# A change to a kernel

A Trainium2 kernel in raw Bass. Each change is traced through the code before it is run; then its result is given, and at the end why.

## The inputs

From the reference program:

~~~python
D_MODEL = 1024
BATCH = 1
SEQ = 1024
DEPTH = 1
DEC_BATCH = 8
DEC_SEQ = 16
PAST_LEN = 128
CHUNK = 64
Q_BLOCK = 128
HEAD_DIM = 64
SB_HEADS = 8
FOX_HEADS = 8
SB_WIDTH = SB_HEADS * HEAD_DIM
FOX_WIDTH = FOX_HEADS * HEAD_DIM
IN_WIDTH = 3 * SB_WIDTH + 3 * FOX_WIDTH + FOX_HEADS
N_GROUPS = 4
EXPERTS_PER_GROUP = 4
N_EXPERTS = N_GROUPS * EXPERTS_PER_GROUP
TOP_K = 2
EXPERT_HIDDEN = 256
N_MOD = 6
RMS_EPS = 1e-6
kernel_name = 'stickbreak_fox_hmoe_stream_step'
_drawn_inputs = setup_inputs
def setup_inputs(seed: int = 0) -> dict:
    key = jax.random.key(seed)
    ks = jax.random.split(key, 32)
    f32 = jnp.float32
    def nrm(k, shape, scale):
        return jax.random.normal(k, shape, f32) * scale
    d = D_MODEL
    return {
        'x_prompt': nrm(ks[0], (BATCH, SEQ, d), 1.0),
        'x_sample': nrm(ks[1], (DEC_BATCH, DEC_SEQ, d), 1.0),
        'cache_sb_k': nrm(ks[2], (DEPTH, DEC_BATCH, SB_HEADS, PAST_LEN, HEAD_DIM), 1.0),
        'cache_sb_v': nrm(ks[3], (DEPTH, DEC_BATCH, SB_HEADS, PAST_LEN, HEAD_DIM), 1.0),
        'cache_fox_k': nrm(ks[4], (DEPTH, DEC_BATCH, FOX_HEADS, PAST_LEN, HEAD_DIM), 1.0),
        'cache_fox_v': nrm(ks[5], (DEPTH, DEC_BATCH, FOX_HEADS, PAST_LEN, HEAD_DIM), 1.0),
        'cache_fox_logf': jax.nn.log_sigmoid(2.0 + nrm(ks[6], (DEPTH, DEC_BATCH, FOX_HEADS, PAST_LEN), 1.0)),
        'c_prompt': nrm(ks[7], (BATCH, d), 1.0),
        'c_sample': nrm(ks[8], (DEC_BATCH, d), 1.0),
        'w_ada': nrm(ks[9], (DEPTH, d, N_MOD * d), d ** -0.5),
        'b_ada': nrm(ks[10], (DEPTH, N_MOD * d), 0.01),
        'g_mix': 1.0 + nrm(ks[11], (DEPTH, d), 0.02),
        'w_in': nrm(ks[12], (DEPTH, d, IN_WIDTH), d ** -0.5),
        'b_f': 2.0 + nrm(ks[13], (DEPTH, FOX_HEADS), 0.1),
        'w_ba': nrm(ks[14], (DEPTH, SB_WIDTH, d), SB_WIDTH ** -0.5),
        'w_bb': nrm(ks[15], (DEPTH, FOX_WIDTH, d), FOX_WIDTH ** -0.5),
        'w_gate': nrm(ks[16], (DEPTH, d, 2 * d), d ** -0.5),
        'b_gate': nrm(ks[17], (DEPTH, 2 * d), 0.01),
        'w_out': nrm(ks[18], (DEPTH, d, d), d ** -0.5),
        'g_moe': 1.0 + nrm(ks[19], (DEPTH, d), 0.02),
        'w_rg': nrm(ks[20], (DEPTH, d, N_GROUPS), d ** -0.5),
        'b_rg': nrm(ks[21], (DEPTH, N_GROUPS), 0.01),
        'w_re': nrm(ks[22], (DEPTH, d, N_EXPERTS), d ** -0.5),
        'b_re': nrm(ks[23], (DEPTH, N_EXPERTS), 0.01),
        'w1': nrm(ks[24], (DEPTH, N_EXPERTS, d, EXPERT_HIDDEN), d ** -0.5),
        'w3': nrm(ks[25], (DEPTH, N_EXPERTS, d, EXPERT_HIDDEN), d ** -0.5),
        'w2': nrm(ks[26], (DEPTH, N_EXPERTS, EXPERT_HIDDEN, d), EXPERT_HIDDEN ** -0.5),
        'g_final': 1.0 + nrm(ks[27], (d,), 0.02),
    }
def setup_inputs(seed=0):
    import zlib
    import numpy as np
    out = dict(_drawn_inputs(seed))
    spreads = {}
    factors = {'b_gate': 22.662,
     'b_rg': 55.438,
     'b_re': 60.634,
     'g_final': 30.141,
     'g_mix': 2.779,
     'cache_fox_logf': 2.843,
     'g_moe': 3.749}
    for name, (base, spread) in spreads.items():
        noise = np.random.default_rng([zlib.crc32(name.encode()), seed]).standard_normal(out[name].shape)
        drawn = base * np.exp(spread * noise) if base else spread * noise
        out[name] = __import__('jax').numpy.asarray(drawn.astype(out[name].dtype))
    for name, factor in factors.items():
        out[name] = (out[name] * factor).astype(out[name].dtype)
    return out
~~~

## The kernel

This version passes the check below. Parts that the changes do not touch are left out, as marked.

~~~python
import concourse.bass as bass
from concourse import mybir
from contextlib import ExitStack
F32 = mybir.dt.float32
F32R = mybir.dt.float32r
BF16 = mybir.dt.bfloat16
I32 = mybir.dt.int32
ACT = mybir.ActivationFunctionType
ALU = mybir.AluOpType
AX = mybir.AxisListType.X
P = 128
D = 1024
KD = D // P
SEQ = 1024
NB, NQ, PAST = 8, 16, 128
T = SEQ + NB * NQ
TT = T // P
CH = 384
NC = T // CH
HD, H = 64, 8
PAIRS = H // 2
PASTS = NB * PAST
SB_Q, SB_K, SB_V = 0, 512, 1024
FX_Q, FX_K, FX_V, FX_F = 1536, 2048, 2560, 3072
NG, EG, NE, EH = 4, 4, 16, 256
SLOT_TILES = 33
MASKED = -1.0e30
EARLY = 1
LO = 32
EPS = 1e-6
class Count:
    def __init__(self, sem, base=0):
        self.sem, self.base, self.n = sem, base, 0
    def inc(self, ins):
        ins.then_inc(self.sem, 1)
        self.n += 1
        return self.value()
    def value(self):
        return self.base + self.n
    def then_wait(self, eng, ins):
        eng.wait_ge(self.sem, self.inc(ins))
def program(nc, x_prompt, x_sample, cache_sb_k, cache_sb_v, cache_fox_k, cache_fox_v, cache_fox_logf,
# ... lines 43 to 45 left out
    scratch = lambda name, shape, dt=F32: nc.dram_tensor(name, shape, dt, kind="Internal").ap()
    ada_d = scratch("ada_d", (6, NB + 1, D))
# ... lines 48 to 56 left out
    def holder(ctx, stage, also=()):
# ... lines 58 to 61 left out
        def sem(name):
            taken.append(nc.alloc_semaphore(f"{stage}_{name}"))
            return taken[-1]
        if stage != "all":
            ctx.callback(give_back)
        sb = lambda name, shape, dt=F32: ctx.enter_context(nc.sbuf_tensor(f"{stage}_{name}", shape, dt))
        return sb, sem
    with top:
        sb, sem = holder(top, "all")
        ident = sb("ident", [P, P])
        identb = sb("identb", [P, P], BF16)
        eps = sb("eps", [P, 1])
        vecT = sb("vecT", [P, 2 * KD])
        slots = sb("slots", [P, 3 * SLOT_TILES])
# ... lines 76 to 89 stand in the diff
                raw = [sb(f"raw{j}", [P, 2, 512]) for j in range(RING)]
# ... lines 91 to 109 stand in the diff
                squared, rooted, inverted, scaled, turned, x_act, x_dve, late_step, late_ready, done_act, done_dve, hi_ready, lo_ready = (
                    sem("squared"), sem("rooted"), sem("inverted"), sem("scaled"), sem("turned"), sem("x_act"), sem("x_dve"), sem("late_step"),
                    sem("late_ready"), sem("done_act"), sem("done_dve"), sem("hi_ready"), sem("lo_ready"))
                block = ctx.enter_context(nc.Block())
                w_ada_v = w_ada[0].rearrange("(k p) n -> p k n", p=P)
                w_v = w_in[0].rearrange("(k p) n -> p k n", p=P)
# ... lines 116 to 124 stand in the diff
                def wait_raw(eng, n):
                    before = [16 if m in at_v else 32 for m in range(n % RING, n + 1, RING)]
                    eng.wait_ge(raw_in[n % RING], sum(before))
                @block.sync
                def _(sp):
# ... lines 130 to 157 left out
                    sp.dma_start(vrow[2 * KD:4 * KD, :], b_ada[0, 0:2 * D].rearrange("(a n) -> a n", n=P)).then_inc(small_in, 16)
                    sp.dma_start(vrow[4 * KD:NV, :], g_mix[0].rearrange("(a n) -> a n", n=P)).then_inc(small_in, 16)
                    for t in range(2, KD):
                        load_x(t)
                        if t % 2 == 1:
# ... lines 163 to 169 stand in the diff
                @block.gpsimd
                def _(pool):
                    step = Count(consts)
                    step.inc(pool.memset(ident[:], 0.0))
                    step.then_wait(pool, pool.memset(eps[:], EPS))
                    step.then_wait(pool, pool.affine_select(out=ident[:], in_=ident[:], compare_op=ALU.not_equal, fill=1.0, base=0,
# ... lines 176 to 183 stand in the diff
                    pe.wait_ge(c_ready, 1)
                    for k in range(KD):
                        m = pe.transpose(G[:, 4, k * 16:k * 16 + NR], csig[:, k * P:(k + 1) * P], ident[0:NR, 0:NR])
                    m.then_inc(c_turned, 1)
                    pe.wait_ge(small_in, 48)
                    pe.transpose(G[:, 5, 0:NV], vrow[:, :], ident[0:NV, 0:NV]).then_inc(vec_turned, 1)
# ... lines 190 to 202 left out
                    def turn_ada(n):
                        pe.wait_ge(ada_row, n + 1)
                        pe.transpose(TB[:, n % 2, P:2 * P], ada[n % 2][:], ident[:]).then_inc(ada_turned, 1)
                    def turn_x(t):
                        pe.wait_ge(scaled, t + 1)
                        if t >= 2:
                            pe.wait_ge(x_dve if on_dve(t - 2) else x_act, n_dve[t - 1] if on_dve(t - 2) else t - 1 - n_dve[t - 1])
                        for k in range(KD):
# ... lines 211 to 225 stand in the diff
                            for q, (a, w) in enumerate(((hhi, wvhi), (hhi, wvlo), (hlo, wvhi))):
                                m = pe.matmul(G[:, i, :], a[:, k, i * P:(i + 1) * P], w[:, k, :], start=k == 0 and q == 0, stop=k == KD - 1 and q == 2)
# ... lines 228 to 234 left out
                            turn_ada(0)
# ... lines 236 to 243 stand in the diff
                        if k == 2:
# ... lines 245 to 251 left out
                    pe.wait_ge(v_done, 1)
# ... lines 253 to 259 stand in the diff
                    act.activation(csig, crow, ACT.Sigmoid).then_inc(c_sig, 1)
                    def root(t):
                        act.wait_ge(x_in[t], 16)
                        act.activation(hlo[:, 0, 0:D], xrow[t % NX][:], ACT.Square, accum_out=ss[:, t:t + 1]).then_inc(squared, 1)
                        act.wait_ge(squared, t + 1)
                        act.activation(ss[:, t:t + 1], ss[:, t:t + 1], ACT.Sqrt, bias=eps[:, 0:1], scale=1.0 / D).then_inc(rooted, 1)
# ... lines 266 to 277 left out
                    def apply(k):
                        act.wait_ge(ada_ready, k // 2 + 1)
                        act.activation(xT[:, k, 0:SEQ], xT[:, k, 0:SEQ], ACT.Identity, bias=adaT[:, 0, k, 0:1], scale=adaT[:, 1, k, 0:1]).then_inc(done_act, 1)
                    def high(k):
                        act.wait_ge(done_dve if k % 2 else done_act, k // 2 + 1)
                        act.wait_ge(late_ready, k // 2 + 1)
                        act.activation(hhi[:, k, :], xT[:, k, :], ACT.Copy).then_inc(hi_ready, 1)
                    act.wait_ge(consts, CONSTS)
# ... lines 286 to 300 stand in the diff
                    all_turned(act)
# ... lines 302 to 305 left out
                    for k in range(2, KD, 2):
# ... lines 307 to 312 left out
                        else:
# ... lines 314 to 322 stand in the diff
                    dve.wait_ge(c_sig, 1)
                    dve.tensor_tensor(csig, csig, crow, ALU.mult).then_inc(c_ready, 1)
                    def finish(n):
                        dve.wait_ge(ada_turned, n + 1)
                        of = lambda b: b.rearrange("p (r k) -> p r k", r=2)[:, :, 2 * n:2 * n + 2].unsqueeze(3).to_broadcast([P, 2, 2, NR])
                        src = TB[:, n % 2, P:2 * P].rearrange("p (r k n) -> p r k n", r=2, n=LO)[:, :, :, 0:NR]
# ... lines 329 to 352 left out
                    def low(k):
                        dve.wait_ge(hi_ready, k + 1)
                        dve.tensor_tensor(hlo[:, k, :], xT[:, k, :], hhi[:, k, :].bitcast(F32), ALU.subtract).then_inc(lo_ready, 1)
                    def low_v(c):
                        dve.wait_ge(v_hi, c + 1)
                        dve.tensor_tensor(wvlo[:, 2 * c:2 * c + 2, :], raw[at_v[c] % RING][:], wvhi[:, 2 * c:2 * c + 2, :].bitcast(F32), ALU.subtract).then_inc(v_lo, 1)
# ... lines 359 to 367 stand in the diff
                            dve.wait_ge(vec_ready, 2)
                        if t >= 2:
                            take_x(t - 2)
# ... lines 371 to 378 stand in the diff
                    apply(1)
# ... lines 380 to 382 left out
                    for n in range(1, NQT):
# ... lines 384 to 386 left out
                        low(2 * n)
# ... lines 388 to 396 stand in the diff
                right = lambda name, shape, dt=F32: ctx.enter_context(nc.sbuf_tensor(f"proj_{name}", shape, dt, side="right"))
                wraw = [right(f"wraw{j}", [P, KD, P]) for j in range(3)]
                whi = [right(f"whi{j}", [P, KD, P], F32R) for j in range(2)]
                wlo = [right(f"wlo{j}", [P, KD, P], F32R) for j in range(2)]
                cache = [right(f"cache{j}", [P, NB, P]) for j in range(2)]
                past = [right("past0", [P, PASTS]), sb("past1", [P, PASTS])]
                qrow = [right(f"qrow{j}", [P, T]) for j in range(2)]
                full = [sb(f"full{j}", [P, T]) for j in range(2)]
                tok = [sb(f"tok{j}", [P, 3 * 512]) for j in range(2)]
                F = sb("F", [H, SEQ + PASTS + P])
                zero = sb("zero", [H, 1])
                e, cl = full[1][0:H, :], cache[0][0:H].rearrange("h b n -> h (b n)")
                NR = NB + 1
                w_in_ = [sem(f"w_in{j}") for j in range(3)]
# ... lines 411 to 417 stand in the diff
                t_out = [sem(f"t_out{j}") for j in range(2)]
# ... lines 419 to 425 stand in the diff
                wg_v = w_gate[0].rearrange("(k p) n -> p k n", p=P)
                qk = lambda p: [("q", 0, p), ("k", 0, p), ("q", 1, p), ("k", 1, p)]
                units = ([("v", 0, c) for c in range(3)] + qk(0) + [("v", 1, c) for c in range(3)] +
                         qk(1) + qk(2) + qk(3) +
                         [x for c in range(KD) for x in ((("g", 2 * c), ("g", 2 * c + 1)) + ((("a", 2 + c // 2, c % 2),) if c < 6 else ()))])
                NU = len(units)
                FIRST_COL = 3
                chunks, splits, need, ring = [], [[] for _ in range(NU + 1)], [0] * NU, {}
                wa_v = w_ada[0].rearrange("(k p) n -> p k n", p=P)
                def wide_chunk(src, col, c, last_use):
                    return (src[:, 2 * c:2 * c + 2, col:col + 512], wvhi[:, 2 * c:2 * c + 2, :].rearrange("p k n -> p (k n)"),
                            wvlo[:, 2 * c:2 * c + 2, :].rearrange("p k n -> p (k n)"), last_use)
                def add(step, chunk):
                    splits[step].append(len(chunks))
                    chunks.append(chunk)
                def add_col(step, u):
# ... lines 442 to 447 left out
                    last_use = max([v for v in ring if ring[v] == m % 2], default=None)
                    ring[u] = m % 2
                    add(step, (src, whi[m % 2][:], wlo[m % 2][:], last_use))
                    need[u] = len(chunks)
                for u in range(1, NU):
                    if units[u][0] not in "va":
                        add_col(u, u)
                    if FIRST_COL + 1 <= u < FIRST_COL + 5:
                        add(u, wide_chunk(w_v, FX_V, u - FIRST_COL - 1, FIRST_COL - 1))
# ... lines 457 to 470 stand in the diff
                act_n, dve_n, k_n, g_n, t_n, a_n = inv("vqkg"), inv("a"), inv("k"), inv("g"), inv("vk"), inv("a")
                q_n = inv("q")
                scale_of = lambda kind: (-1.0 if kind[1] else 1.0) * HD ** -0.5
# ... lines 474 to 486 stand in the diff
                @block.sync
                def _(sp):
                    def load(c):
                        if c >= 3:
                            sp.wait_ge(w_lo, c - 2)
                        src, hi, _, _ = chunks[c]
# ... lines 493 to 515 left out
                    def store(u):
# ... lines 517 to 533 left out
                        elif kind[0] == "q":
                            j = (q_n[u] - 1) % 2
                            sp.wait_ge(ev_act, act_n[u])
                            sp.dma_start(qk_d[qk_row(kind)], qrow[j][:]).then_inc(q_out[j], 16)
                        elif kind[0] == "k":
                            j = (k_n[u] - 1) % 2
                            sp.wait_ge(ev_act, act_n[u])
                            sp.dma_start(qk_d[qk_row(kind)], full[j][:]).then_inc(k_out[j], 16)
# ... lines 542 to 548 stand in the diff
                            if u == NU - 1:
                                sp.dma_start(gate_d[kind[1]], last_gate[:]).then_inc(last_out, 16)
                            else:
                                sp.dma_start(gate_d[kind[1]], full[j][:]).then_inc(g_out[j], 16)
                    def store_k(u):
                        kind = units[u]
                        f, p = kind[1:]
# ... lines 556 to 580 stand in the diff
                        load(c)
                    for u in range(NU + 2):
                        if u < NU:
                            for c in range(n_split[u - 1] + 3 if u else 3, min(n_split[u] + 3, NCH)):
                                load(c)
                            if units[u][0] == "g" and g_n[u] == 1:
# ... lines 587 to 592 left out
                        if 1 <= u <= NU:
                            c = cache_at(u - 1)
                            if c is not None:
                                store_cache(c)
                                if c + 2 < 8:
                                    load_cache(c + 2)
# ... lines 599 to 610 stand in the diff
                        sp.wait_ge(t_out[j], t_before[j][-1])
# ... lines 612 to 638 stand in the diff
                        if need[u]:
                            pe.wait_ge(w_lo, need[u])
                        if u >= 2:
# ... lines 642 to 647 stand in the diff
                                    t = 3 * kind[2] + i
                                    for q, (a, w) in enumerate(((hhi, wvhi), (hhi, wvlo), (hlo, wvhi))):
# ... lines 650 to 671 stand in the diff
                    def high(c):
                        _, hi, _, last_use = chunks[c]
                        act.wait_ge(w_in_[c % 3], 16 * (c // 3 + 1))
                        if last_use is not None:
                            act.wait_ge(prod_done, last_use)
                        src = wraw[c % 3][:]
                        if len(hi.shape) == 2:
                            src = src.rearrange("p k n -> p (k n)")
                        act.activation(hi, src, ACT.Copy).then_inc(w_hi, 1)
                    for u in range(NU):
# ... lines 682 to 699 left out
                        elif kind[0] == "q":
# ... lines 701 to 703 left out
                            act.activation(three(qrow[n % 2]), src, ACT.Copy, scale=scale_of(kind)).then_inc(ev_act, 1)
                        elif kind[0] == "k":
                            m = k_n[u] - 1
# ... lines 707 to 720 stand in the diff
                            act.activation(three(last_gate if u == NU - 1 else full[j]), src, ACT.Sigmoid, bias=vecT[:, kind[1]:kind[1] + 1]).then_inc(ev_act, 1)
                @block.vector
                def _(dve):
                    def low(c):
                        _, hi, lo, last_use = chunks[c]
                        dve.wait_ge(w_hi, c + 1)
                        if last_use is not None:
                            dve.wait_ge(prod_done, last_use)
                        src = wraw[c % 3][:]
                        if len(hi.shape) == 2:
# ... lines 731 to 736 stand in the diff
                        dve.scalar_tensor_tensor(z[:], z[:], 0.0, e, ALU.min, ALU.subtract).then_inc(logf_ready, 1)
                        dve.wait_ge(logf_ready, 1)
                        dve.wait_ge(cl_in, 16)
                        none = lambda n: zero[:, 0:1].to_broadcast([H, n])
                        step.inc(dve.tensor_tensor_scan(F[:, 0:SEQ], z[:, 0:SEQ], none(SEQ), 0.0, ALU.add, ALU.add))
                        for b in range(NB):
# ... lines 743 to 750 left out
                    for u in range(NU):
                        kind = units[u]
                        if u + 1 < NU:
# ... lines 754 to 757 left out
                        if u and units[u - 1][0] == "k":
# ... lines 759 to 787 stand in the diff
            with ctx:
                sb, sem = holder(ctx, "items", (first_in, last_out))
# ... lines 790 to 976 left out
                    def turn(n, chunks=range(4)):
                        if fox(n):
                            pe.wait_ge(fox_ready, n_fx(n + 1))
                        else:
                            pe.wait_ge(sb_ready, n + 1)
                        squares = [(b, e) for b in range(nblocks(n)) for e in both]
                        for c in chunks:
                            if c >= uses[n + 1] - uses[n]:
                                continue
                            x = uses[n] + c
                            if x >= 2:
                                pe.wait_ge(t_taken, x - 1)
                            for i, (b, e) in enumerate(squares[4 * c:4 * c + 4]):
                                m = pe.transpose(TB[:, x % 2, i * P:(i + 1) * P], S[n % (AHEAD + 1)][:, e, b * P:(b + 1) * P], ident[:])
                            m.then_inc(turned, 1)
# ... lines 992 to 1351 left out
                bias = sb("bias", [P, NG + NE])
# ... lines 1353 to 1523 left out
                    def turn(t):
                        if t < TT - 1:
                            pe.wait_ge(h2_ready, t + 1)
                        else:
                            pe.wait_ge(half_turn, 1)
                        if t:
                            pe.wait_ge(h2T_ready, t)
                        for k in range(KD):
                            if t == TT - 1 and k == 4:
                                pe.wait_ge(h2_ready, TT)
                            m = pe.transpose(G[:, 4 + k // 4, (k % 4) * P:(k % 4 + 1) * P], h2[t % 2][:, k * P:(k + 1) * P], ident[:])
                        m.then_inc(h2_turned, 1)
# ... lines 1536 to 2139 left out
        first_in, last_out = nc.alloc_semaphore("first_in"), nc.alloc_semaphore("last_out")
        with nc.sbuf_tensor("wide", [P, 2, KD, D], F32R, side="right") as wide:
            whi, wlo = wide[:, 0], wide[:, 1]
        with nc.sbuf_tensor("last_gate", [P, T], F32, side="right") as last_gate:
# ... lines 2144 to 2154 stand in the diff
        share = slots[:, 2 * SLOT_TILES:3 * SLOT_TILES]
        with nc.sbuf_tensor("yhi", [P, KD, T], F32R, side="right") as yhi, nc.sbuf_tensor("ylo", [P, KD, T], F32R, side="right") as ylo, \
                nc.sbuf_tensor("q_place", [P, 3, T], F32, side="right") as q_place, \
                nc.sbuf_tensor("early_raw", [P, 2, 4, P], F32, side="right") as early_raw, \
                nc.sbuf_tensor("early_hi", [P, 2, 4, P], F32R, side="right") as early_hi, \
                nc.sbuf_tensor("early_lo", [P, 2, 4, P], F32R, side="right") as early_lo:
# ... lines 2161 to 2163 left out
            with nc.sbuf_tensor("spent", [P, (KD + 2) * D], F32) as spent:
# ... lines 2165 to 2168 left out
        with nc.sbuf_tensor("plain", [P, 2, KD, D], F32, side="right") as plain:
# ... lines 2170 to 2194 left out
~~~

## The check

Each version is built for the chip and then run in the instruction-level simulator with its race detector on. The run must end, and the outputs must be finite and agree with the reference within bounds. A version can fail by a data race, a semaphore race, a deadlock, NaN or inf, wrong values, a read of memory that it has not written, or a refusal by the build. The simulator fills memory that was never written with NaN and refuses most reads of bytes that still belong to an earlier tile. The race detector takes semaphore waits and drains, with what follows from them, as order. Queue order serves between TensorE's matmuls and transposes, except in the row-tile case below; on another engine it does not order a compute instruction's write after an earlier compute instruction's read, whatever the distance. It also counts as data races, when nothing orders them, two engines on one PSUM bank and 32-partition quadrant, reads included; two matmuls from different row tiles of one tiling mode into one bank and quadrant; and two Pool instructions in which different Q7 cores both read or both write the same 16 partitions, the cores being counted from each operand's start partition. A wait on an engine's compute instruction covers its earlier compute instructions. Most reads of SBUF or PSUM bytes last written under another tensor's name are refused, padding included.

## Change 1, to the kernel above

~~~diff
--- before.py
+++ after.py
@@ -76,14 +76,14 @@
         cT = slots[:, 0:KD * (NB + 1)].rearrange("p (k n) -> p k n", n=NB + 1)
         G = top.enter_context(nc.psum_tensor("G", [P, 6, 512], F32))
         TB = top.enter_context(nc.psum_tensor("TB", [P, 2, 512], F32))
-        def stage_pre(hhi, hlo, both, wvhi, wvlo, z):
+        def stage_pre(hhi, hlo, wvhi, wvlo, z):
             ctx = ExitStack()
             with ctx:
                 sb, sem = holder(ctx, "pre")
                 NR = NB + 1
                 NX = 6
-                W = LO + NR
                 NQT = 4
+                FS = T // 4
                 RING = 8
                 xrow = [sb(f"xrow{j}", [P, D]) for j in range(NX)]
                 xT = sb("xT", [P, KD, T])
@@ -91,19 +91,17 @@
                 c32 = sb("c32", [P, KD, LO])
                 ada = [sb(f"ada{j}", [P, P]) for j in range(2)]
                 fraw = sb("fraw", [P, KD, H])
-                fw = sb("fw", [P, KD, LO + H], F32R)
                 adaT = sb("adaT", [P, 2, KD, NR])
                 NV = 2 * KD + 2 * KD + KD
                 crow, csig, vrow = xT[0:NR, 0, 0:D], xT[0:NR, 1, 0:D], xT[0:NV, 2, 0:P]
                 vec = sb("vec", [P, 3 * KD])
-                bf = sb("bf", [H, 1])
+                bf = sb("bf", [P, 1])
                 ss = sb("ss", [P, TT])
                 c_in, small_in, bf_in, f_in = sem("c_in"), sem("small_in"), sem("bf_in"), sem("f_in")
                 x_in = [sem(f"x_in{t}") for t in range(TT)]
                 raw_in = [sem(f"raw_in{j}") for j in range(RING)]
-                consts, c_sig, c_ready, c_turned, c_placed, both_hi = (
-                    sem("consts"), sem("c_sig"), sem("c_ready"), sem("c_turned"), sem("c_placed"), sem("both_hi"))
-                f_hi, f_lo, f_done, z_act, vec_turned, vec_ready = sem("f_hi"), sem("f_lo"), sem("f_done"), sem("z_act"), sem("vec_turned"), sem("vec_ready")
+                consts, c_sig, c_ready, c_turned, c_placed = sem("consts"), sem("c_sig"), sem("c_ready"), sem("c_turned"), sem("c_placed")
+                f_done, vec_turned, vec_ready = sem("f_done"), sem("vec_turned"), sem("vec_ready")
                 v_hi, v_lo, v_done, chunk_done, ada_row, ada_turned, ada_step, ada_ready = (
                     sem("v_hi"), sem("v_lo"), sem("v_done"), sem("chunk_done"), sem("ada_row"), sem("ada_turned"),
                     sem("ada_step"), sem("ada_ready"))
@@ -116,9 +114,11 @@
                 w_mod = w_ada[0, :, 0:2 * D].rearrange("(k p) (r n) -> p k r n", p=P, r=2)
                 at_w = [c + c // 4 for c in range(16)]
                 at_v = [5 * c + 4 for c in range(4)]
-                CONSTS = 2 + 1 + 1 + 3
+                CONSTS = 2 + 1 + 1 + 1
                 on_dve = lambda t: t % 2 == 1
                 n_dve = [sum(1 for i in range(t) if on_dve(i)) for t in range(TT + 1)]
+                def forget_strip(j):
+                    return G[LO * j:LO * j + H, 3, 0:FS]
                 def all_turned(eng):
                     eng.wait_ge(x_act, TT - n_dve[TT])
                     eng.wait_ge(x_dve, n_dve[TT])
@@ -163,7 +163,8 @@
                             load(t // 2)
                     load_x(TT - 1)
                     load(4)
-                    sp.dma_start(bf[:], b_f.rearrange("a h -> h a")).then_inc(bf_in, 16)
+                    for j in range(4):
+                        sp.dma_start(bf[LO * j:LO * j + H, :], b_f.rearrange("a h -> h a")).then_inc(bf_in, 16)
                     sp.dma_start(fraw[:], w_v[:, :, FX_F:FX_F + H]).then_inc(f_in, 16)
                     for n in range(5, 20):
                         load(n)
@@ -176,8 +177,6 @@
                                                             pattern=[[-1, P]], channel_multiplier=1))
                     step.inc(pool.tensor_copy(identb[:], ident[:]))
                     step.inc(pool.memset(c32[:], 0.0))
-                    step.inc(pool.memset(both[:].bitcast(F32), 0.0))
-                    step.then_wait(pool, pool.memset(fw[:].bitcast(F32), 0.0))
                 @block.tensor
                 def _(pe):
                     pe.wait_ge(consts, CONSTS)
@@ -211,15 +210,15 @@
                             m = pe.transpose(G[:, 2 * (t % 2) + k // 4, (k % 4) * P:(k % 4 + 1) * P], xrow[t % NX][:, k * P:(k + 1) * P], ident[:])
                         m.then_inc(turned, 1)
                     def forget_part(k):
-                        pe.wait_ge(hi_ready, k + 1)
-                        pe.wait_ge(lo_ready, k + 1)
-                        for q, a in enumerate((hhi, hlo)):
-                            for c in range(NC):
-                                m = pe.matmul(G[0:LO + H, 3 + c, 0:CH], fw[:, k, :], a[:, k, c * CH:(c + 1) * CH],
-                                              start=k == 0 and q == 0, stop=k == KD - 1 and q == 1)
+                        pe.wait_ge(done_dve if k % 2 else done_act, k // 2 + 1)
+                        pe.wait_ge(late_ready, k // 2 + 1)
+                        for j in range(4):
+                            m = pe.matmul(forget_strip(j), fraw[:, k, :], xT[:, k, j * FS:(j + 1) * FS], start=k == 0, stop=k == KD - 1)
                         if k == KD - 1:
                             m.then_inc(f_done, 1)
                     def value_part(k):
+                        pe.wait_ge(hi_ready, k + 1)
+                        pe.wait_ge(lo_ready, k + 1)
                         if k % 2 == 0:
                             pe.wait_ge(v_lo, k // 2 + 1)
                         for i in range(3):
@@ -236,8 +235,7 @@
                     for c in range(4, 8):
                         products(c)
                     turn_ada(1)
-                    pe.wait_ge(f_hi, 1)
-                    pe.wait_ge(f_lo, 1)
+                    pe.wait_ge(f_in, 16)
                     pe.wait_ge(vec_ready, 2)
                     for k in range(KD):
                         forget_part(k)
@@ -253,7 +251,6 @@
                 def banks(t):
                     return G[:, 2 * (t % 2):2 * (t % 2) + 2, :].rearrange("p c (k n) -> p (c k) n", n=P)
                 c_cols = G[:, 4, 0:P].rearrange("p (k n) -> p k n", n=16)[:, :, 0:NR]
-                tokens = lambda b: b.rearrange("h (c n) -> h c n", n=CH)
                 @block.scalar
                 def _(act):
                     act.wait_ge(c_in, 32)
@@ -286,15 +283,12 @@
                     root(0)
                     act.wait_ge(c_turned, 1)
                     act.activation(c32[:, :, 0:NR], c_cols, ACT.Copy).then_inc(c_placed, 1)
-                    act.activation(both[:, :, 0:NR], c_cols, ACT.Copy).then_inc(both_hi, 1)
                     for t in range(TT):
                         if t:
                             root(t)
                         if t >= 2:
                             take_x(t - 2)
                     take_ada(0)
-                    act.wait_ge(f_in, 16)
-                    act.activation(fw[:, :, 0:H], fraw[:], ACT.Copy).then_inc(f_hi, 1)
                     take_x(TT - 2)
                     take_x(TT - 1)
                     high_v(0)
@@ -314,9 +308,10 @@
                             high(k + 1)
                         if k == 2:
                             take_ada(2)
-                    act.wait_ge(bf_in, 16)
+                    act.wait_ge(bf_in, 64)
                     act.wait_ge(f_done, 1)
-                    act.activation(tokens(z[:]), G[0:H, 3:6, 0:CH], ACT.Identity, bias=bf[:, 0:1]).then_inc(z_act, 1)
+                    for j in range(4):
+                        act.activation(z[:, j * FS:(j + 1) * FS], forget_strip(j), ACT.Identity, bias=bf[LO * j:LO * j + H, 0:1])
                 @block.vector
                 def _(dve):
                     step = Count(ada_step)
@@ -359,9 +354,8 @@
                     for t in range(TT):
                         scale(t)
                         if t == 0:
-                            dve.wait_ge(both_hi, 1)
+                            dve.wait_ge(c_placed, 1)
                             dve.tensor_copy(cT, c_cols)
-                            dve.tensor_tensor(both[:, :, LO:W], c_cols, both[:, :, 0:NR].bitcast(F32), ALU.subtract)
                             dve.wait_ge(vec_turned, 1)
                             dve.tensor_copy(vecT[:], G[:, 5, 0:2 * KD]).then_inc(vec_ready, 1)
                             dve.tensor_copy(vec[:], G[:, 5, 2 * KD:NV]).then_inc(vec_ready, 1)
@@ -371,8 +365,6 @@
                     take_x(TT - 2)
                     take_x(TT - 1)
                     finish(0)
-                    dve.wait_ge(f_hi, 1)
-                    dve.tensor_tensor(fw[:, :, LO:LO + H], fraw[:], fw[:, :, 0:H].bitcast(F32), ALU.subtract).then_inc(f_lo, 1)
                     low_v(0)
                     all_turned(dve)
                     late(0)
@@ -388,9 +380,7 @@
                         low(2 * n + 1)
                         if n < NQT - 1:
                             finish(n + 1)
-                    dve.wait_ge(z_act, 1)
-                    dve.tensor_tensor(tokens(z[:]), G[LO:LO + H, 3:6, 0:CH], tokens(z[:]), ALU.add)
-        def stage_project(hhi, hlo, both, wvhi, wvlo, z, first_q, first_in, last_gate, last_out):
+        def stage_project(hhi, hlo, wvhi, wvlo, z, first_q, first_in, last_gate, last_out, ada_raw):
             ctx = ExitStack()
             with ctx:
                 sb, sem = holder(ctx, "proj")
@@ -411,7 +401,7 @@
                 cache_in = [sem(f"cache_in{j}") for j in range(2)]
                 cl_in, padded = sem("cl_in"), sem("padded")
                 w_hi, w_lo, prod_done, ev_act, ev_dve = sem("w_hi"), sem("w_lo"), sem("prod_done"), sem("ev_act"), sem("ev_dve")
-                k_turned, k_taken, c_turned, c_taken = sem("k_turned"), sem("k_taken"), sem("c_turned"), sem("c_taken")
+                k_turned, c_turned = sem("k_turned"), sem("c_turned")
                 f_act, f_dve, e_ready, logf_ready, F_ready = sem("f_act"), sem("f_dve"), sem("e_ready"), sem("logf_ready"), sem("F_ready")
                 q_out = [sem(f"q_out{j}") for j in range(2)]
                 k_out = [sem(f"k_out{j}") for j in range(2)]
@@ -419,7 +409,7 @@
                 g_out = [sem(f"g_out{j}") for j in range(2)]
                 c_out = [sem(f"c_out{j}") for j in range(2)]
                 lf_out = sem("lf_out")
-                a_in, a_out = [sem(f"a_in{j}") for j in range(2)], [sem(f"a_out{j}") for j in range(2)]
+                a_in, a_out, a_w = sem("a_in"), sem("a_out"), [sem(f"a_w{j}") for j in range(2)]
                 a_step = sem("a_step")
                 block = ctx.enter_context(nc.Block())
                 w_v = w_in[0].rearrange("(k p) n -> p k n", p=P)
@@ -457,14 +447,6 @@
                         if u == FIRST_COL + 4:
                             for v in range(u, u + 3):
                                 need[v] = len(chunks)
-                    for ahead in (1, 0):
-                        if u + ahead < NU and units[u + ahead][0] == "a":
-                            _, r, half = units[u + ahead]
-                            last_use = u + ahead - 3 if (r, half) != (2, 0) else FIRST_COL + 6
-                            for c in (0, 1) if ahead else (2, 3):
-                                add(u, wide_chunk(wa_v, r * D + half * 512, c, last_use))
-                            if not ahead:
-                                need[u] = len(chunks)
                 NCH = len(chunks)
                 n_split = [sum(len(s) for s in splits[:u + 1]) for u in range(NU + 1)]
                 inv = lambda kinds: [sum(1 for x in units[:u + 1] if x[0] in kinds) for u in range(NU)]
@@ -474,13 +456,15 @@
                 qk_row = lambda kind: 8 * kind[1] + (4 if kind[0] == "k" else 0) + kind[2]
                 cache_at = lambda u: g_n[u] // 2 - 1 if units[u][0] == "g" and g_n[u] % 2 == 0 else None
                 K_UNITS = 8
+                V_DONE = FIRST_COL + 6
+                a_units = [u for u in range(NU) if units[u][0] == "a"]
+                a_bias, a_gain = tok[0][:, 0:6 * P], tok[0][:, 6 * P:8 * P]
+                a_row = lambda n: tok[1][:, n * P:(n + 1) * P]
                 V_STORES, K_STORES = lambda c: 16 * (1 + (3 if c < 2 else 2 + NB)), 16 * (2 + NB)
                 t_bytes = [V_STORES(x[2]) if x[0] == "v" else K_STORES for x in units if x[0] in "vk"]
                 t_before = [[sum(b for i, b in enumerate(t_bytes[:n]) if i % 2 == j) for n in range(len(t_bytes) + 1)] for j in range(2)]
                 def banks(u):
                     return G[:, 3 * (u % 2):3 * (u % 2) + 3, :]
-                def turned_k(m, part):
-                    return (TB[:, 0, :], TB[:, 1, :], TB[:, 0, 0:P])[part]
                 @block.gpsimd
                 def _(pool):
                     pool.memset(zero[:], 0.0).then_inc(padded, 1)
@@ -542,7 +526,9 @@
                         elif kind[0] == "a":
                             _, r, half = kind
                             sp.wait_ge(ev_dve, dve_n[u])
-                            sp.dma_start(ada_d[r, :, half * 512:(half + 1) * 512], tok[a_n[u] % 2][0:NR, 0:512]).then_inc(a_out[a_n[u] % 2], 16)
+                            for j in range(4):
+                                col = half * 512 + j * P
+                                sp.dma_start(ada_d[r, :, col:col + P], a_row(a_n[u] - 1)[LO * j:LO * j + NR, :]).then_inc(a_out, 16)
                         else:
                             j = g_n[u] % 2
                             sp.wait_ge(ev_act, act_n[u])
@@ -556,25 +542,27 @@
                         j = (t_n[u] - 1) % 2
                         o_p, o_s = (fxk_p, fxk_s) if f else (sbk_p, sbk_s)
                         kt = tok[j][:, 0:T].rearrange("p (t n) -> p t n", n=P)
-                        sp.wait_ge(k_taken, 3 * k_n[u])
+                        sp.wait_ge(k_turned, k_n[u])
                         for h in range(2):
                             sp.dma_start(o_p[0, 0, 2 * p + h].rearrange("(t p) d -> p t d", p=P), kt[:, 0:TT - 1, h * HD:(h + 1) * HD]).then_inc(t_out[j], 16)
                         for b in range(NB):
                             sp.dma_start(o_s[0, b, 2 * p:2 * p + 2].rearrange("h q d -> q h d"),
                                          kt[b * NQ:(b + 1) * NQ, TT - 1, :].rearrange("q (h d) -> q h d", d=HD)).then_inc(t_out[j], 16)
-                    def load_bias(u):
-                        _, r, half = units[u]
-                        stage = tok[a_n[u] % 2]
-                        if a_n[u] == 1:
-                            for j in range(2):
-                                sp.wait_ge(t_out[j], t_before[j][-1])
-                        if a_n[u] >= 3:
-                            sp.wait_ge(a_out[a_n[u] % 2], 16 * ((a_n[u] - 1) // 2))
-                        col = r * D + half * 512
-                        sp.dma_start(stage[0:NR, 512:1024], b_ada[:, col:col + 512].to_broadcast([NR, 512])).then_inc(a_in[a_n[u] % 2], 16)
-                        sp.dma_start(stage[0:NR, 1024:1536], g_moe[:, half * 512:(half + 1) * 512].to_broadcast([NR, 512])).then_inc(a_in[a_n[u] % 2], 16)
+                    def load_bias():
+                        for j in range(2):
+                            sp.wait_ge(t_out[j], t_before[j][-1])
+                        b_rows = b_ada[:, 2 * D:5 * D].rearrange("a (u j i) -> a j u i", j=4, i=P)
+                        g_rows = g_moe.rearrange("a (u j i) -> a j u i", j=4, i=P)
+                        for j in range(4):
+                            rows = slice(LO * j, LO * (j + 1))
+                            sp.dma_start(a_bias[rows].rearrange("p (u i) -> p u i", i=P), b_rows[:, j].to_broadcast([LO, 6, P])).then_inc(a_in, 16)
+                            sp.dma_start(a_gain[rows].rearrange("p (u i) -> p u i", i=P), g_rows[:, j].to_broadcast([LO, 2, P])).then_inc(a_in, 16)
+                    def load_a(n):
+                        _, r, half = units[a_units[n]]
+                        sp.wait_ge(prod_done, V_DONE if n < 2 else a_units[n - 2])
+                        sp.dma_start(ada_raw[:, n % 2], wa_v[:, :, r * D + half * 512:r * D + (half + 1) * 512]).then_inc(a_w[n % 2], 16)
                     def store_cache(c):
-                        sp.wait_ge(c_taken, c + 1)
+                        sp.wait_ge(c_turned, c + 1)
                         sp.dma_start(kc_d[c], past[c % 2][:]).then_inc(c_out[c % 2], 16)
                     sp.dma_start(cl.rearrange("h (b k) -> h b k", k=PAST), cache_fox_logf[0].rearrange("b h k -> h b k")).then_inc(cl_in, 16)
                     for c in range(3):
@@ -599,12 +587,16 @@
                             store(u - 1)
                         if u >= 2 and units[u - 2][0] == "k":
                             store_k(u - 2)
-                        if u < NU and units[u][0] == "a":
-                            load_bias(u)
+                        if u in (V_DONE + 5, V_DONE + 9):
+                            load_a((u - V_DONE) // 4 - 1)
+                        if u - 1 in a_units[:4]:
+                            load_a(a_units.index(u - 1) + 2)
+                        if u == a_units[0]:
+                            load_bias()
                     sp.wait_ge(lf_out, 48)
                     for j in range(2):
                         sp.wait_ge(c_out[j], 16 * 4)
-                        sp.wait_ge(a_out[j], 16 * 3)
+                    sp.wait_ge(a_out, 64 * 6)
                     for j in range(2):
                         sp.wait_ge(q_out[j], 16 * 4)
                         sp.wait_ge(k_out[j], 16 * 4)
@@ -612,27 +604,6 @@
                         sp.wait_ge(g_out[j], 16 * (8 if j else 7))
                 @block.tensor
                 def _(pe):
-                    def turn_k(u, part):
-                        m = k_n[u] - 1
-                        if part == 0:
-                            pe.wait_ge(ev_act, act_n[u])
-                            if m:
-                                pe.wait_ge(k_taken, 3 * m)
-                        if part == 2:
-                            pe.wait_ge(k_taken, 3 * m + 1)
-                        src = full[m % 2]
-                        for b in range(4 * part, min(4 * part + 4, TT)):
-                            x = pe.transpose(turned_k(m, part)[:, (b % 4) * P:(b % 4 + 1) * P], src[:, b * P:(b + 1) * P], ident[:])
-                        x.then_inc(k_turned, 1)
-                    def turn_cache(c):
-                        pe.wait_ge(cache_in[c % 2], 32 * (c // 2 + 1))
-                        if c == 0:
-                            pe.wait_ge(k_taken, 3 * K_UNITS)
-                        else:
-                            pe.wait_ge(c_taken, c)
-                        for b in range(NB):
-                            x = pe.transpose(TB[:, b // 4, (b % 4) * P:(b % 4 + 1) * P], cache[c % 2][:, b, :], ident[:])
-                        x.then_inc(c_turned, 1)
                     for u in range(1, NU):
                         kind = units[u]
                         g = 3 * (u % 2)
@@ -642,6 +613,8 @@
                             pe.wait_ge(ev_act, act_n[u - 2])
                         if u >= 2 and dve_n[u - 2]:
                             pe.wait_ge(ev_dve, dve_n[u - 2])
+                        if kind[0] == "a":
+                            pe.wait_ge(a_w[(a_n[u] - 1) % 2], 16 * ((a_n[u] + 1) // 2))
                         for k in range(KD):
                             if kind[0] == "v":
                                 for i in range(3):
@@ -650,22 +623,15 @@
                                         m = pe.matmul(G[:, g + i, :], a[:, k, t * P:(t + 1) * P], w[:, k, :],
                                                       start=k == 0 and q == 0, stop=k == KD - 1 and q == 2)
                             elif kind[0] == "a":
-                                for q, w in enumerate((wvhi, wvlo)):
-                                    m = pe.matmul(G[0:LO + NR, g, :], both[:, k, :], w[:, k, :], start=k == 0 and q == 0, stop=k == KD - 1 and q == 1)
+                                for j in range(4):
+                                    m = pe.matmul(G[LO * j:LO * j + NR, g, 0:P], cT[:, k, :], ada_raw[:, (a_n[u] - 1) % 2, k, j * P:(j + 1) * P],
+                                                  start=k == 0, stop=k == KD - 1)
                             else:
                                 r = ring[u]
                                 for q, (w, a) in enumerate(((whi, hhi), (whi, hlo), (wlo, hhi))):
                                     for c in range(NC):
                                         m = pe.matmul(G[:, g + c, 0:CH], w[r][:, k, :], a[:, k, c * CH:(c + 1) * CH],
                                                       start=k == 0 and q == 0, stop=k == KD - 1 and q == 2)
-                            if u and units[u - 1][0] == "k":
-                                if k == 3:
-                                    turn_k(u - 1, 0)
-                                    turn_k(u - 1, 1)
-                                if k == 6:
-                                    turn_k(u - 1, 2)
-                            if k == 3 and cache_at(u) is not None:
-                                turn_cache(cache_at(u))
                         m.then_inc(prod_done, 1)
                 @block.scalar
                 def _(act):
@@ -707,14 +673,14 @@
                             if m < 2:
                                 act.wait_ge(lf_out, 48)
                             else:
-                                act.wait_ge(k_turned, 3 * (m - 1))
+                                act.wait_ge(k_turned, m - 1)
                                 act.wait_ge(k_out[m % 2], 16 * (m // 2))
                             act.activation(three(full[m % 2]), src, ACT.Copy).then_inc(ev_act, 1)
                         elif kind[0] == "g":
                             n = g_n[u]
                             j = n % 2
                             if n <= 2:
-                                act.wait_ge(k_turned, 3 * K_UNITS)
+                                act.wait_ge(k_turned, K_UNITS)
                                 act.wait_ge(k_out[j], 16 * 4)
                             else:
                                 act.wait_ge(g_out[j], 16 * ((n - 1) // 2))
@@ -731,6 +697,11 @@
                             src = src.rearrange("p k n -> p (k n)")
                         dve.tensor_tensor(lo, src, hi.bitcast(F32), ALU.subtract).then_inc(w_lo, 1)
                     a_count = Count(a_step)
+                    def turn(out, src):
+                        for i in range(4):
+                            for j in range(4):
+                                x = dve.transpose(out[LO * j:LO * (j + 1), :, LO * i:LO * (i + 1)], src[LO * i:LO * (i + 1), :, LO * j:LO * (j + 1)])
+                        return x
                     def forget():
                         step = Count(f_dve)
                         dve.wait_ge(e_ready, 1)
@@ -759,29 +730,26 @@
                             m, n = k_n[u - 1] - 1, t_n[u - 1] - 1
                             if n >= 2:
                                 dve.wait_ge(t_out[n % 2], t_before[n % 2][n])
-                            for part in range(3):
-                                w = min(512, T - 512 * part)
-                                dve.wait_ge(k_turned, 3 * m + part + 1)
-                                dve.tensor_copy(tok[n % 2][:, 512 * part:512 * part + w], turned_k(m, part)[:, 0:w]).then_inc(k_taken, 1)
+                            dve.wait_ge(ev_act, act_n[u - 1])
+                            turn(tok[n % 2][:, 0:T].rearrange("p (t n) -> p t n", n=P), full[m % 2][:].rearrange("p (t n) -> p t n", n=P)).then_inc(k_turned, 1)
                         c = cache_at(u)
                         if c is not None:
-                            dve.wait_ge(c_turned, c + 1)
+                            dve.wait_ge(cache_in[c % 2], 32 * (c // 2 + 1))
                             if c >= 2:
                                 dve.wait_ge(c_out[c % 2], 16 * (c // 2))
-                            dve.tensor_copy(past[c % 2][:].rearrange("p (c n) -> p c n", n=512), TB[:, 0:2, :]).then_inc(c_taken, 1)
+                            turn(past[c % 2][:].rearrange("p (b n) -> p b n", n=P), cache[c % 2][:]).then_inc(c_turned, 1)
                         if kind[0] == "a":
                             _, r, half = kind
-                            st = tok[a_n[u] % 2][0:NR, :]
-                            dve.wait_ge(a_in[a_n[u] % 2], 32 * ((a_n[u] + 1) // 2))
+                            n = a_n[u] - 1
+                            if n == 0:
+                                dve.wait_ge(a_in, 8 * 16)
                             dve.wait_ge(prod_done, u)
-                            if a_n[u] >= 3:
-                                dve.wait_ge(a_out[a_n[u] % 2], 16 * ((a_n[u] - 1) // 2))
-                            step = a_count
-                            step.then_wait(dve, dve.tensor_tensor(st[:, 0:512], G[0:NR, 3 * (u % 2), :], st[:, 512:1024], ALU.add))
-                            ins = dve.tensor_tensor(st[:, 0:512], G[LO:LO + NR, 3 * (u % 2), :], st[:, 0:512], ALU.add)
+                            rows = slice(0, 3 * LO + NR)
+                            row = a_row(n)[rows]
+                            ins = dve.tensor_tensor(row, G[rows, 3 * (u % 2), 0:P], a_bias[rows, n * P:(n + 1) * P], ALU.add)
                             if r == 4:
-                                step.then_wait(dve, ins)
-                                ins = dve.scalar_tensor_tensor(st[:, 0:512], st[:, 0:512], 1.0, st[:, 1024:1536], ALU.add, ALU.mult)
+                                a_count.then_wait(dve, ins)
+                                ins = dve.scalar_tensor_tensor(row, row, 1.0, a_gain[rows, half * P:(half + 1) * P], ALU.add, ALU.mult)
                             ins.then_inc(ev_dve, 1)
         def stage_items(yhi, ylo, first_q, first_in, last_out, early):
             ctx = ExitStack()
@@ -2144,11 +2112,13 @@
             pass
         with nc.sbuf_tensor("y_place", [P, 2, KD, T], F32R, side="right"), nc.sbuf_tensor("first_q", [P, 3, T], F32, side="right") as first_q:
             pass
-        with nc.sbuf_tensor("both", [P, KD, LO + NB + 1], F32R) as both, nc.sbuf_tensor("zf", [H, T], F32) as zf:
+        with nc.sbuf_tensor("ada_raw", [P, 2, KD, 512], F32, side="right") as ada_raw:
+            pass
+        with nc.sbuf_tensor("zf", [H, T], F32) as zf:
             with nc.sbuf_tensor("hhi", [P, KD, T], F32R) as hhi, nc.sbuf_tensor("hlo", [P, KD, T], F32R) as hlo, \
                     nc.sbuf_tensor("wvhi", [P, KD, 512], F32R, side="right") as wvhi, nc.sbuf_tensor("wvlo", [P, KD, 512], F32R, side="right") as wvlo:
-                stage_pre(hhi, hlo, both, wvhi, wvlo, zf)
-                stage_project(hhi, hlo, both, wvhi, wvlo, zf, first_q, first_in, last_gate, last_out)
+                stage_pre(hhi, hlo, wvhi, wvlo, zf)
+                stage_project(hhi, hlo, wvhi, wvlo, zf, first_q, first_in, last_gate, last_out, ada_raw)
         tile_expert = sb("tile_expert", [P, SLOT_TILES], I32)
         tile_side = sb("tile_side", [P, SLOT_TILES], I32)
         token, dest = (slots[:, j * SLOT_TILES:(j + 1) * SLOT_TILES].bitcast(I32) for j in range(2))
~~~

### Trace

1. Hunks in order.
   - Signatures lose `both`. `stage_pre` gains `FS = 288` and `forget_strip(j)` in bank 3, and drops `fw`, `both_hi`, `f_hi`, `f_lo`, `z_act`.
   - `bf` becomes [P,1] with four loads; `CONSTS` becomes 5.
   - `forget_part` is fp32 on `fraw`/`xT`; the hi/lo waits move to `value_part`.
   - ACT writes `z` in four pieces.
   - In project, `ada_raw`, `a_w`, `V_DONE`, `a_bias`, `a_gain` and `a_row` arrive, and `a_in` and `a_out` each become one semaphore. The "a" weight chunks leave.
   - The PE transposes through TB become DVE `turn`. `k_taken`/`c_taken` become `k_turned`/`c_turned`.
   - The tail places `ada_raw` on the right side.

2. `CONSTS`: the increments are memset ident, memset eps, affine_select, identb copy and c32 memset, which makes 5. `2 + 1 + 1 + 1` agrees. The removed `then_wait` stood on the `fw` memset, the last Pool instruction of the block, so no later Pool instruction there relied on it.

3. `cT` size: NB = 8, so NR = 9 and 8·9 = 72 columns, inside the 99 of `slots`. DVE writes it after `c_placed` 1, which ACT raises on its read of bank 4. Its next reader is PE in project, behind the end of the pre block. The old last op on `z` also carried no increment, yet project consumed `z`, so stage order already rests on the block's end.

4. Forget strips: outputs are `G[32j:32j+8, 3, 0:288]`, 1152 bytes in one bank, K = 128, so one row tile and four column tiles. The Trainium skill's PSUM page says a first matmul clears bits over the bank times only the quadrants it writes. Does strip 1's start at k=0 then wipe strip 0? It does not, because the quadrants differ. Strips j = 0..3 cover tokens 0..1151.

5. Readiness of `xT[:, k]`: `forget_part` waits `done_dve`/`done_act` and `late_ready` at k//2+1, exactly what `high(k)` waits. At k=0 that is `done_act` 1 and `late_ready` 1. `late(0)` follows `all_turned(dve)`, so every `take_x` read of bank 3 is finished. `fraw` is covered by `f_in` 16. `value_part(k)` takes both k+1 waits for `hhi` and `hlo`, and uses banks 0–2.

6. The four activations read partitions 32j..32j+7 and write `z` at 0..7. Start partitions are 0/32/64/96, and the bias slice starts in the same place. `bf_in` 64 matches four loads, and `f_done` sits on the last strip matmul. The column ranges of `z` are disjoint, so those writes need no order among themselves.

7. Unit numbering: v 0–2, qk 3–6, v 7–9, qk 10–21, then g,g,a with a at 24, 27, 30, 33, 36, 39, and g 40–43. `V_DONE` = 9 is the last v unit. `prod_done` equals u after unit u.

8. `ada_raw` bytes: 2·8·512·4 = 32768, equal to `wvhi` plus `wvlo` at 16384 each, from the same right edge. Can the load overwrite live v weights? `load_a(0)` at u=14 and `load_a(1)` at u=18 both wait `prod_done` 9, past the last read. For n=2 at u=25 the wait is 24; for n=5 at u=34 it is 33. `a_w` counts: n=0 and n=1 want 16, n=2 wants 32, n=5 wants 48. Each second load follows a unit that waited for the first. `last_gate` may share these bytes; ACT writes it for u=43 after that product, past the last read at 39.

9. Ada matmuls: `G[32j:32j+9, g, 0:128]`, fp32, K=128, with start and stop per quadrant. Bank g was last read by unit u-2; PE waits `act_n[u-2]` and `dve_n[u-2]`. Unit 26 follows `ev_dve` 1 for unit 24's bank.

10. DVE reads partitions 0..104, including 9..31 of each quadrant, which this unit did not write. Is that unwritten memory? Unit 22 (bank 0) and unit 25 (bank 3) wrote all 128 partitions at columns 0:384. The data is stale but finite, under the name G, and stores take only rows `LO*j:LO*j+NR`. `a_bias` and `a_gain` cover all 32 rows per j.

11. Bias layout: 3072 = 6·4·128, and unit n is column block n because r = 2+n//2, half = n%2. `a_gain` picks `half`, with g_moe 1024 = 2·4·128. Columns end at 768 and 1024 in a 1536-wide tile. `a_in` is 8·16 = 128. `a_out` is 4·16·6 = 384 = 64·6. For r=4, `then_wait` orders the in-place second op.

12. `tok` reuse: `load_bias` at u=24 waits all of `t_out` on both tiles. The last K store, `store_k(21)`, is issued at u=23, so the waits can be met. DVE's writes into `tok[1]` follow `a_in`, itself after those waits.

13. `turn`: input block (i,j), [32, 9, 32] for K and [32, 8, 32] for the cache, goes to out[32j.., :, 32i..]. For K, source rows are features and the result rows are tokens, matching `kt`. For the cache, keys×features become features×keys with b outer, the old order. All slices stay in range and partition starts are multiples of 32. The Trainium skill's Vector page gives 32×32 blocks SBUF to SBUF; it does not say how a three-dimensional pattern is treated. Streaming nine blocks of 32 for K, eight for the cache, is consistent with it.

14. Handshakes of `turn`: DVE waits `ev_act` for the K unit and `t_out` for the tile. ACT reuses `full[m%2]` at m≥2 with `k_turned` ≥ m-1, covering turn m-2. Gates wait for 8. `store_k` waits `k_n[u]`. The increment on the sixteenth transpose covers the earlier ones.

15. Cache: c=0 comes at u=23, c=7 at u=43. DVE waits `cache_in` 32·(c//2+1) and, from c=2, `c_out`. SP waits `c_turned` c+1 before storing and before `load_cache(c+2)`. The body of `load_cache` is left out.

16. Deadlock question at u=24: DVE waits `a_in`; SP issues it after storing unit 23 and cache 0. Those need `prod_done` 23 and DVE's iteration 23, neither needing `a_in`. PE's unit 24 needs `a_w[0]`, issued at 14. At u=25 SP waits `prod_done` 24, already implied by `store(24)`. The cycle does not form. Fewer chunks only shorten `NCH`, and `need` stays 0 for a units.

17. Space: `both`, `fw` shrink the left side, and `ada_raw` adds no live bytes beyond `wvhi`/`wvlo`. Left-out lines might still name a removed object, but no printed one does.

18. Forecast: no fault emerges from the printed lines. The riskiest new access is the `ada_raw` load over the v weights, closed by `sp.wait_ge(prod_done, V_DONE if n < 2 else a_units[n - 2])`. The remaining doubt is the builder's view of the three-dimensional `dve.transpose`. A pass is expected.

Verdict before the run: it passes the check (chance of passing: 81 in 100).

### Result

The version passed the check. It also gave the right result on a Trainium2 chip.

## Why change 1 passed

A near version failed with a data race:

~~~text
PsumBankConflict: PSUM bank conflict (core 0): DVE READ(G) and the earlier Activation READ(G) both use PSUM bank 4, partitions 0-31, and nothing orders them: the earlier instruction is Activation instruction #4 and engine DVE is only synchronized with Activation instructions through #3.
Prior Instruction I-543 : ACT Activation wait:S[pre_c_turned]>=1 out=[dt.float32@pre_c32_set:[[256, 128], [32, 8], [1, 9]]] in=[dt.float32@G_set+2048:[[3072, 128], [16, 8], [1, 9]], 0, 1, 0] func=ActivationFunctionType.Copy  update:S[pre_c_placed]++1
[cut]
~~~

From that version to this one:

~~~diff
--- before.py
+++ after.py
@@ -355,5 +355,5 @@
                         scale(t)
                         if t == 0:
-                            dve.wait_ge(c_turned, 1)
+                            dve.wait_ge(c_placed, 1)
                             dve.tensor_copy(cT, c_cols)
                             dve.wait_ge(vec_turned, 1)
~~~

The delicate spot is the removed `both` copy. In the kernel before the change, `dve.wait_ge(both_hi, 1)` followed ACT's second read of `c_cols`, so DVE's own read of `c_cols` in PSUM bank 4 came after both ACT reads of it. The change deletes `both_hi`. ACT still reads `c_cols` once, into `c32`, and raises `c_placed`; `dve.wait_ge(c_placed, 1)` puts `dve.tensor_copy(cT, c_cols)` after that read.

The near version waited on `c_turned`, which PE raises. That orders DVE after the transposes only, and ACT's activation waits on the same semaphore, so both reads of bank 4 could run together. The message names that pair: DVE READ(G) against the Activation that waits `pre_c_turned` and updates `pre_c_placed`, with DVE synchronized only through Activation #3.

The deciding rule is in the message and the check: two engines on one bank and quadrant conflict, reads included. The Trainium skill's PSUM page agrees, with ScalarE-read against VectorE-read measured to raise a collision on trn2. The near version on a chip: not run.

The other new risks hold too. The four forget strips lie in separate quadrants, and `load_a` waits on `prod_done` before overwriting the value weights.

The trace in hindsight. The forecast was right. Step 3 closed the place where the near version failed: DVE reads bank 4 only after `c_placed` 1, raised on ACT's read. Step 18 ranked the `ada_raw` load as riskiest; its closing line is sound. Step 10 is wrong in one detail: `rows` ends at partition 104, so DVE reads the rows 9..31 that the unit did not write in the first three quadrants only, and just rows 0..8 of the fourth; its conclusion stands. Step 13 rested on a guess about the three-dimensional `dve.transpose`; the right chip result settles that for these shapes. Step 15 left the body of `load_cache` open and step 17 left unprinted uses of removed names open; the pass covers both for the check.

To carry over. When a removed instruction carried the semaphore that kept two engines' reads of one PSUM bank apart, check that the replacement wait is on the other reader's completion, not on the producer both readers share.
